# A change to a kernel

A Trainium2 kernel in Tile. Each change is traced through the code before it is run; then its result is given, and at the end why.

## The reference

~~~python
import math
import jax, jax.numpy as jnp
from jax import lax
import numpy as np
D_MODEL = 1024
BATCH = 1
SEQ = 2048
DEPTH = 1
D_CONV = 512
CONV_K = 3
N_HEADS = 8
HEAD_DIM = 64
D_ATTN = N_HEADS * HEAD_DIM
N_IDX_HEADS = 8
IDX_DIM = 64
TOPK_MAX = 256
Q_BLOCK = 128
N_BUCKETS = 32
MAX_EXACT = 16
MAX_DISTANCE = 128
D_FF = -(-8 * D_MODEL // (3 * 256)) * 256
EPS = 1e-6
PROJ_SIZES = (
    D_CONV, D_CONV, D_CONV,
    D_ATTN, HEAD_DIM, HEAD_DIM,
    N_IDX_HEADS * IDX_DIM, IDX_DIM,
    N_IDX_HEADS,
    D_MODEL, D_MODEL,
)
N_PROJ = int(sum(PROJ_SIZES))
PROJ_SPLITS = [int(v) for v in np.cumsum(PROJ_SIZES)[:-1]]
kernel_name = "hybrid_shortconv_dsa_gated_block"
def rms_norm(x, g):
    xf = x.astype(jnp.float32)
    y = xf * lax.rsqrt(jnp.mean(xf * xf, axis=-1, keepdims=True) + EPS)
    return (y * g.astype(jnp.float32)).astype(x.dtype)
def rel_bucket(dist):
    n = jnp.maximum(dist, 0)
    large = MAX_EXACT + (jnp.log(jnp.maximum(n, 1).astype(jnp.float32) / MAX_EXACT)
                         / math.log(MAX_DISTANCE / MAX_EXACT)
                         * (N_BUCKETS - MAX_EXACT)).astype(jnp.int32)
    large = jnp.minimum(large, N_BUCKETS - 1)
    return jnp.where(n < MAX_EXACT, n, large)
def short_conv_mixer(gate_b, gate_c, x_a, conv_w):
    u = gate_c * x_a
    rhs = conv_w[:, None, :].astype(u.dtype)
    y = lax.conv_general_dilated(u, rhs, window_strides=(1,), padding=[(CONV_K - 1, 0)],
                                 dimension_numbers=("NWC", "WIO", "NWC"),
                                 feature_group_count=D_CONV)
    return gate_b * y
def dsa_attention(q, k, v, iq, ik, iw, rel_bias):
    bsz, seq_len = q.shape[0], q.shape[1]
    k_top = min(TOPK_MAX, seq_len // 4)
    n_blk = seq_len // Q_BLOCK
    iw = iw * (N_IDX_HEADS ** -0.5 * IDX_DIM ** -0.5)
    s_pos = jnp.arange(seq_len, dtype=jnp.int32)
    t_blocks = s_pos.reshape(n_blk, Q_BLOCK)
    def to_blocks(a):
        return jnp.moveaxis(a.reshape(bsz, n_blk, Q_BLOCK, *a.shape[2:]), 1, 0)
    gather = jax.vmap(lambda arr, ind: arr[ind])
    def block_fn(args):
        q_b, iq_b, iw_b, t_b = args
        dots = jnp.einsum("bthd,bsd->bths", iq_b, ik)
        score = jnp.einsum("bth,bths->bts", iw_b, jax.nn.relu(dots)).astype(jnp.float32)
        causal = s_pos[None, :] <= t_b[:, None]
        score = jnp.where(causal[None], score, -jnp.inf)
        _, idx = lax.top_k(score, k_top)
        valid = idx <= t_b[None, :, None]
        k_sel = gather(k, idx)
        v_sel = gather(v, idx)
        logits = jnp.einsum("bthd,btkd->bhtk", q_b, k_sel).astype(jnp.float32) * (HEAD_DIM ** -0.5)
        bias = rel_bias[rel_bucket(t_b[None, :, None] - idx)]
        logits = logits + jnp.moveaxis(bias, -1, 1).astype(jnp.float32)
        logits = jnp.where(valid[:, None], logits, -jnp.inf)
        p = jax.nn.softmax(logits, axis=-1).astype(v.dtype)
        o = jnp.einsum("bhtk,btkd->bthd", p, v_sel)
        return o.reshape(bsz, Q_BLOCK, D_ATTN)
    out = lax.map(block_fn, (to_blocks(q), to_blocks(iq), to_blocks(iw), t_blocks))
    return jnp.moveaxis(out, 0, 1).reshape(bsz, seq_len, D_ATTN)
def setup_inputs(seed: int = 0) -> dict:
    key = jax.random.key(seed)
    ks = jax.random.split(key, 16)
    f32 = jnp.float32
    nrm = lambda k, shape, scale: jax.random.normal(k, shape, f32) * scale
    return {
        "x": nrm(ks[0], (BATCH, SEQ, D_MODEL), 1.0),
        "g_mix": 1.0 + nrm(ks[1], (DEPTH, D_MODEL), 0.02),
        "w_in": nrm(ks[2], (DEPTH, D_MODEL, N_PROJ), D_MODEL ** -0.5),
        "b_gate": nrm(ks[3], (DEPTH, 2 * D_MODEL), 0.02),
        "conv_w": nrm(ks[4], (DEPTH, CONV_K, D_CONV), CONV_K ** -0.5),
        "w_branch_a": nrm(ks[5], (DEPTH, D_CONV, D_MODEL), D_CONV ** -0.5),
        "w_branch_b": nrm(ks[6], (DEPTH, D_ATTN, D_MODEL), D_ATTN ** -0.5),
        "w_out": nrm(ks[7], (DEPTH, D_MODEL, D_MODEL), D_MODEL ** -0.5),
        "rel_bias": nrm(ks[8], (N_BUCKETS, N_HEADS), 0.5),
        "g_ffn": 1.0 + nrm(ks[9], (DEPTH, D_MODEL), 0.02),
        "w_ffn_gate": nrm(ks[10], (DEPTH, D_MODEL, D_FF), D_MODEL ** -0.5),
        "w_ffn_up": nrm(ks[11], (DEPTH, D_MODEL, D_FF), D_MODEL ** -0.5),
        "w_ffn_down": nrm(ks[12], (DEPTH, D_FF, D_MODEL), D_FF ** -0.5),
        "g_final": 1.0 + nrm(ks[13], (D_MODEL,), 0.02),
    }
def reference(x, g_mix, w_in, b_gate, conv_w, w_branch_a, w_branch_b, w_out, rel_bias,
              g_ffn, w_ffn_gate, w_ffn_up, w_ffn_down, g_final):
    bsz, seq_len, _ = x.shape
    for layer in range(DEPTH):
        h = rms_norm(x, g_mix[layer])
        proj = h @ w_in[layer]
        (c_b, c_c, c_x, q, k, v, iq, ik, iw, g_a, g_b) = jnp.split(proj, PROJ_SPLITS, axis=-1)
        y_a = short_conv_mixer(c_b, c_c, c_x, conv_w[layer]) @ w_branch_a[layer]
        attn = dsa_attention(q.reshape(bsz, seq_len, N_HEADS, HEAD_DIM), k, v,
                             iq.reshape(bsz, seq_len, N_IDX_HEADS, IDX_DIM), ik, iw, rel_bias)
        y_b = attn @ w_branch_b[layer]
        gates = jax.nn.sigmoid(jnp.concatenate([g_a, g_b], axis=-1) + b_gate[layer])
        merged = gates[..., :D_MODEL] * y_a + gates[..., D_MODEL:] * y_b
        x = x + merged @ w_out[layer]
        h2 = rms_norm(x, g_ffn[layer])
        x = x + (jax.nn.silu(h2 @ w_ffn_gate[layer]) * (h2 @ w_ffn_up[layer])) @ w_ffn_down[layer]
    return rms_norm(x, g_final)
_drawn_inputs = setup_inputs
def setup_inputs(seed=0):
    import zlib
    import numpy as np
    out = dict(_drawn_inputs(seed))
    spreads = {}
    factors = {'b_gate': 8.0, 'rel_bias': 3.096, 'g_ffn': 4.255, 'g_final': 2.743}
    for name, (base, spread) in spreads.items():
        noise = np.random.default_rng([zlib.crc32(name.encode()), seed]).standard_normal(out[name].shape)
        drawn = base * np.exp(spread * noise) if base else spread * noise
        out[name] = __import__('jax').numpy.asarray(drawn.astype(out[name].dtype))
    for name, factor in factors.items():
        out[name] = (out[name] * factor).astype(out[name].dtype)
    return out
~~~

## The kernel

This version passes the check below. Parts that the changes do not touch are left out, as marked.

~~~python
import math
from contextlib import ExitStack
import numpy as np
import concourse.bass as bass
import concourse.tile as tile
from concourse import mybir
from concourse.masks import make_identity
F32 = mybir.dt.float32
F32R = mybir.dt.float32r
BF16 = mybir.dt.bfloat16
F16 = mybir.dt.float16
I32 = mybir.dt.int32
U8 = mybir.dt.uint8
I8 = mybir.dt.int8
AF = mybir.ActivationFunctionType
ALU = mybir.AluOpType
PSUM = bass.MemoryType.PSUM
DRAM = bass.MemoryType.DRAM
P = 128
L = 2048
D = 1024
KT = D // P
NB = L // P
CH = 512
NC = L // CH
NH = 8
# ... lines 27 to 29 left out
NEG = -1e30
EPS = 1e-6
C_B, C_C, C_X, C_Q, C_K, C_IQ, C_IK, C_GA = 0, 512, 1024, 1536, 2048, 2176, 2688, 2760
NBUCKETS = 32
LOW = 1 << 20
def _mark(nc, label):
    MARKS.append((int(nc.get_next_instruction_name().split("-")[1]), label))
MARKS = []
def cut(n):
    blocks = n // P
    parts = -(-blocks // 4)
    out, s = [], 0
    for i in range(parts):
        w = (blocks - s + (parts - i) - 1) // (parts - i)
        out.append((s * P, w * P))
        s += w
    return out
def trunk_kernel(tc, x, g_mix, w_in, b_gate, conv_w, w_a, w_b, w_out, rel_bias,
# ... lines 48 to 50 left out
    const = root.enter_context(tc.tile_pool(name="const", bufs=1))
    dram = root.enter_context(tc.tile_pool(name="dram", bufs=1, space=DRAM))
    def pool(stack, name, bufs=1, **kw):
        return stack.enter_context(tc.tile_pool(name=name, bufs=bufs, reuse_waits="tile", **kw))
    IQ = [dram.tile([NH, P, CH], F32R, name=f"IQ{c}") for c in range(NC)]
    QS = [dram.tile([NH, P, CH], F32R, name=f"QS{c}") for c in range(NC)]
    KS = [dram.tile([2, P, CH], F32R, name=f"KS{c}") for c in range(NC)]
    VS = [dram.tile([4, P, P], F32R, name=f"VS{c}") for c in range(NC)]
    YT = [dram.tile([512, CH], F32, name=f"YT{c}") for c in range(NC)]
# ... lines 60 to 65 stand in the diff
    ones = const.tile([P, 64], F32, name="ones")
    nc.gpsimd.memset(ones, 1.0)
    nhalf = const.tile([P, 1], F32, name="nhalf")
    nc.gpsimd.memset(nhalf, -0.5)
    cmin = const.tile([P, P], F32, name="cmin")
    nc.gpsimd.memset(cmin, 3e38)
    nc.gpsimd.affine_select(out=cmin, in_=cmin, compare_op=ALU.is_ge, fill=-3e38, base=0,
                            pattern=[[-1, P]], channel_multiplier=1)
    cadd = const.tile([P, 2 * P], BF16, name="cadd")
# ... lines 75 to 77 left out
    vecT = const.tile([P, 28], F32, name="vecT")
    bg = const.tile([P, 16], F32, name="bg")
    sbound = const.tile([P, NB], F32, name="sbound")
    for b in range(NB):
        nc.gpsimd.memset(sbound[:, b:b + 1], 0.5 - (2 * TOPK - (b + 1) * P))
# ... lines 83 to 88 stand in the diff
    def split_w(hi, lo, raw, lo_eng):
        nc.scalar.activation(hi, raw, AF.Copy)
        lo_eng.tensor_tensor(lo, raw, hi.bitcast(F32), op=ALU.subtract)
    def rms_h(xt, h, gB, small, sq):
        ss = small.tile([P, 1], F32, name="ss", tag="ss", bufs=3)
        nc.scalar.activation(sq, xt, AF.Square, accum_out=ss)
        ms = small.tile([P, 1], F32, name="ms", tag="ms", bufs=3)
        nc.gpsimd.tensor_scalar(ms, ss, 1.0 / D, EPS, op0=ALU.mult, op1=ALU.add)
        rs = small.tile([P, 1], F32, name="rs", tag="rs", bufs=3)
        nc.gpsimd.tensor_tensor(rs, ms, nhalf, op=ALU.pow)
        nc.vector.scalar_tensor_tensor(h, xt, rs, gB, op0=ALU.mult, op1=ALU.mult)
    def transpose_h(h, hi, lo, pool_, tag, o):
        for kk in range(0, KT, 4):
            tp = pool_.tile([P, CH], F32, name=tag, tag=tag)
            for j in range(4):
                nc.tensor.transpose(tp[:, j * P:(j + 1) * P], h[:, (kk + j) * P:(kk + j + 1) * P], ident)
            tv = tp.rearrange("p (k t) -> p k t", k=4)
            nc.scalar.activation(hi[:, kk:kk + 4, o:o + P], tv, AF.Copy)
            nc.vector.tensor_tensor(lo[:, kk:kk + 4, o:o + P], tv, hi[:, kk:kk + 4, o:o + P].bitcast(F32),
                                    op=ALU.subtract)
    def mm3(ps, whi, wlo, xhi, xlo, start, stop):
        nc.tensor.matmul(ps, whi, xhi, start=start, stop=False)
        nc.tensor.matmul(ps, whi, xlo, start=False, stop=False)
        nc.tensor.matmul(ps, wlo, xhi, start=False, stop=stop)
    a_stack = ExitStack()
    hTp = pool(a_stack, "hTp")
    hThi, hTlo = [], []
    for c in range(NC):
        hThi.append(hTp.tile([P, KT, CH], F32R, name=f"hThi{c}"))
        hTlo.append(hTp.tile([P, KT, CH], F32R, name=f"hTlo{c}"))
    IKH = hTp.tile([P, L], F32R, name="IKH")
    IKL = hTp.tile([P, L], F32R, name="IKL")
    small = pool(a_stack, "smallA")
    wp = pool(a_stack, "wpA")
    fp = pool(a_stack, "fpA")
    tk = pool(a_stack, "tk", side="right")
    mmp = pool(a_stack, "mmA", bufs=4, space=PSUM)
    scp = pool(a_stack, "scA", bufs=3, space=PSUM)
    tpp = pool(a_stack, "tpA", bufs=1, space=PSUM)
    def load_win(c0, m):
        hi, lo = [], []
        for k0 in range(0, KT, 4):
            raw = wp.tile([P, 4, P], F32, name="raw", tag="raw", bufs=2)
            nc.sync.dma_start(out=raw[:, :, 0:m],
                              in_=w_in[0, k0 * P:(k0 + 4) * P, c0:c0 + m].rearrange("(k p) m -> p k m", p=P))
            hi.append(wp.tile([P, 4, P], F32R, name="whi", tag="whi", bufs=3))
            lo.append(wp.tile([P, 4, P], F32R, name="wlo", tag="wlo", bufs=3))
            split_w(hi[-1][:, :, 0:m], lo[-1][:, :, 0:m], raw[:, :, 0:m], nc.gpsimd)
        return hi, lo
    def proj(c0, m, evac, chunks=range(NC)):
        _mark(nc, f'proj{c0}')
        hi, lo = load_win(c0, m)
        for c in chunks:
            ps = mmp.tile([P, CH], F32, name="mm", tag="mm")
            for k in range(KT):
                mm3(ps[0:m], hi[k // 4][:, k % 4, 0:m], lo[k // 4][:, k % 4, 0:m], hThi[c][:, k, :], hTlo[c][:, k, :],
                    k == 0, k == KT - 1)
            evac(c, ps)
    def f2(shape=(P, CH), dtype=F32):
        return fp.tile(list(shape), dtype, name="f2", tag="f2", bufs=4)
# ... lines 149 to 153 left out
    def evac_ik(c, ps):
        cs = slice(c * CH, (c + 1) * CH)
# ... lines 156 to 158 left out
        tp = tpp.tile([P, CH], F32, name="tp", tag="tp")
# ... lines 160 to 174 left out
    def evac_kv(c, ps):
# ... lines 176 to 181 left out
        nc.scalar.copy(v[0:64], ps[64:128])
        tp = tpp.tile([P, CH], F32, name="tp", tag="tp")
        for j in range(4):
            nc.tensor.transpose(tp[:, j * 64:(j + 1) * 64], v[0:64, j * P:(j + 1) * P], ident[0:64, 0:64])
        vs = f2((P, 4, P), F32R)
        tv = tp[:, 0:256].rearrange("p (j d) -> p j d", d=64)
# ... lines 188 to 199 stand in the diff
                nc.tensor.matmul(sc[:, 0:w], iqb[:, h, :], IKL[:, s0:s0 + w], start=False, stop=True)
                r = tk.tile([P, CH], F32, name="r", tag="r", bufs=2)
# ... lines 202 to 219 stand in the diff
        neg = tiny("neg" + e, I32)
        nc.vector.tensor_scalar(neg, cnt, float(TOPK), -1.0, op0=ALU.is_lt, op1=ALU.mult)
        c = tiny("c" + e, I32)
        nc.vector.tensor_scalar(c, neg, 1 << 30, None, op0=ALU.bitwise_xor)
        for bit in range(30, 30 - bits, -1):
            cnt = count(ALU.is_ge, xs, c.bitcast(F32), n, e)
# ... lines 226 to 231 left out
    def refine(b, xs, n, c):
        e = "s"
# ... lines 234 to 246 stand in the diff
            nc.scalar.activation(g, sm, AF.Sign, bias=sbound[:, b:b + 1])
            if k < 23:
                n2 = tiny("nc", F32)
                nc.scalar.activation(n2, g, AF.Identity, scale=st[:, k:k + 1], bias=nc_)
# ... lines 251 to 254 left out
        nc.vector.scalar_tensor_tensor(up2, up, -1.0, nc_, op0=ALU.mult, op1=ALU.subtract)
        cnt = count(ALU.is_ge, xs, up2, n, e)
        dn = tiny("dn", F32)
        nc.vector.tensor_scalar(dn, cnt, float(TOPK), st[:, 22:23], op0=ALU.is_lt, op1=ALU.mult)
        r = tiny("res", F32)
        nc.vector.tensor_tensor(r, up2, dn, op=ALU.add)
        return r
    def topk(b, S, sign_engine):
        _mark(nc, f'topk{b}')
        n = (b + 1) * P
        e = "s" if sign_engine else "v"
        if sign_engine:
            thr = refine(b, S[:, 0:n], n, descend(S[:, 0:n], n, e, 8))
        else:
            thr = descend(S[:, 0:n], n, e, 31).bitcast(F32)
        cnt = count(ALU.is_gt, S[:, 0:n], thr, n, e)
        need = tiny("need" + e, F32)
        nc.vector.tensor_scalar(need, cnt, -1.0, float(TOPK), op0=ALU.mult, op1=ALU.add)
# ... lines 273 to 281 stand in the diff
            nc.vector.tensor_copy(prev, cs[:, w - 1:w])
            nc.vector.scalar_tensor_tensor(eq[:, 0:w], cs[:, 0:w], need, eq[:, 0:w], op0=ALU.is_le, op1=ALU.mult)
# ... lines 284 to 297 stand in the diff
        vecs = px.tile([28, P], F32, name="vecs")
        nc.sync.dma_start(out=vecs[0:16], in_=b_gate[0].rearrange("(r c) -> r c", c=P))
        nc.sync.dma_start(out=vecs[16:28], in_=conv_w[0].rearrange("j (r c) -> (j r) c", c=P))
        vp = tpp.tile([P, CH], F32, name="tp", tag="tp")
# ... lines 302 to 307 stand in the diff
                nc.sync.dma_start(out=xt, in_=x[0, i * P:(i + 1) * P, :])
                sq = px.tile([P, D], U8, name="sq", tag="sq", bufs=1)
                rms_h(xt, xt, gB, small, sq)
                transpose_h(xt, hThi[c], hTlo[c], scp, "sc", i % 4 * P)
            proj(C_IK, 72, evac_ik, (c,))
# ... lines 313 to 323 stand in the diff
            nc.scalar.activation(g, ps, AF.Tanh, bias=bg[:, j:j + 1], scale=0.5)
            nc.sync.dma_start(out=GT[c][j * P:(j + 1) * P, :], in_=g)
        return evac
    def conv_tile(ch):
# ... lines 328 to 334 stand in the diff
                nc.scalar.copy(U[:, o:o + CH], ps)
            def evac_x(c, ps):
                o = 2 + c % 2 * CH
                nc.vector.tensor_tensor(U[:, o:o + CH], ps, U[:, o:o + CH], op=ALU.mult)
            def evac_b(c, ps):
                y = f2()
# ... lines 341 to 345 left out
                nc.vector.tensor_tensor(y, ps, y, op=ALU.mult)
                nc.sync.dma_start(out=YT[c][ch * P:(ch + 1) * P, :], in_=y)
            cks = (2 * half, 2 * half + 1)
            proj(C_C + ch * P, P, evac_c, cks)
            proj(C_X + ch * P, P, evac_x, cks)
            if half == 0:
# ... lines 352 to 515 stand in the diff
                nc.gpsimd.tensor_tensor(ta, ta, tb, op=ALU.add)
                split_w(mg[i][0][:, j, :], mg[i][1][:, j, :], ta, nc.gpsimd)
        for tt in range(8):
            xt = x2p.tile([P, D], F32, name="x2", tag="x2", bufs=8)
# ... lines 520 to 570 stand in the diff
                ghi, glo = col_tile(w_g, f)
                uhi, ulo = col_tile(w_u, f)
                for i in range(2):
                    g = gup.tile([P, CH], F32, name="gu", tag="gu")
                    for k in range(KT):
                        mm3(g, ghi[:, k, :], glo[:, k, :], hT[i][0][:, k, :], hT[i][1][:, k, :], k == 0, k == KT - 1)
                    u = gup.tile([P, CH], F32, name="gu", tag="gu")
# ... lines 578 to 584 left out
                raw = raw4()
# ... lines 586 to 590 left out
            for tt in range(8):
                i, o = divmod(tt * P, CH)
                for n in range(2):
                    ns = slice(n * CH, (n + 1) * CH)
                    ps = dnp.tile([P, CH], F32, name="dn", tag="dn")
                    for e in range(2):
                        mm3(ps, hid[i][0][:, e, o:o + P], hid[i][1][:, e, o:o + P], wd[e][0][:, ns], wd[e][1][:, ns],
                            e == 0, e == 1)
                    nc.vector.scalar_tensor_tensor(x2[tt][:, ns], ps, 0.5, x2[tt][:, ns], op0=ALU.mult, op1=ALU.add)
        _mark(nc, f'F{half}')
        gF = raw4()
        nc.sync.dma_start(out=gF, in_=bcast(g_final))
        for tt in range(8):
            h = raw4()
            rms_h(x2[tt], h, gF, small, h)
# ... lines 606 to 612 stand in the diff
    large = 16 + (np.log(np.maximum(n, 1).astype(np.float32) / np.float32(16)) / np.float32(math.log(8.0))
                  * np.float32(16)).astype(np.int32)
    bucket = np.where(n < 16, n, np.minimum(large, NBUCKETS - 1))
    sel = np.zeros((NBUCKETS, 384), np.float32)
# ... lines 617 to 622 left out
def kernel(**inputs):
# ... lines 624 to 627 left out
    for name in _INS + ["bucket_selector"]:
        a = _bucket_selector() if name == "bucket_selector" else np.ascontiguousarray(inputs[name])
        arrays[f"in_{name}_dram"] = a
        args.append(nc.dram_tensor(f"in_{name}_dram", a.shape, mybir.dt.from_np(a.dtype), kind="ExternalInput").ap())
    args.append(nc.dram_tensor("out_0_dram", (1, L, D), F32, kind="ExternalOutput").ap())
# ... lines 633 to 636 left out
~~~

## The check

Each version is built for the chip and then run in the instruction-level simulator with its race detector on. The run must end, and the outputs must be finite and agree with the reference within bounds. A version can fail by a data race, a semaphore race, a deadlock, NaN or inf, wrong values, a read of memory that it has not written, or a refusal by the build. The simulator fills memory that was never written with NaN and refuses most reads of bytes that still belong to an earlier tile. Tile gives a tile its slot at its first write; tiles of one tag take their slots in the order in which the code first writes them, while other ready work may be reordered; a deadlock over slots is found when the kernel is built. The race detector takes semaphore waits and drains, with what follows from them, as order. Queue order serves between TensorE's matmuls and transposes, except in the row-tile case below; on another engine it does not order a compute instruction's write after an earlier compute instruction's read, whatever the distance. It also counts as data races, when nothing orders them, two engines on one PSUM bank and 32-partition quadrant, reads included; two matmuls from different row tiles of one tiling mode into one bank and quadrant; and two Pool instructions in which different Q7 cores both read or both write the same 16 partitions, the cores being counted from each operand's start partition. A wait on an engine's compute instruction covers its earlier compute instructions. Most reads of SBUF or PSUM bytes last written under another tensor's name are refused, padding included.

## Change 1, to the kernel above

~~~diff
--- before.py
+++ after.py
@@ -60,6 +60,7 @@
     AT = [dram.tile([512, CH], F32, name=f"AT{c}") for c in range(NC)]
     GT = [dram.tile([2 * D, CH], F32, name=f"GT{c}") for c in range(NC)]
     MS = [dram.tile([P, (b + 1) * P], BF16, name=f"MS{b}") for b in range(NB)]
+    SD = [dram.tile([P, (b + 1) * P], F32, name=f"SD{b}") for b in range(NB)]
     BS = dram.tile([P, NH, 384], F32, name="BS")
     ident = const.tile([P, P], F32, name="ident")
     make_identity(nc, ident)
@@ -83,6 +84,10 @@
     pows = const.tile([P, 24], F32, name="pows")
     for k in range(24):
         nc.gpsimd.memset(pows[:, k:k + 1], -(2.0 ** -(k + 1)))
+    zero = const.tile([P, 1], F32, name="zero")
+    nc.gpsimd.memset(zero, 0.0)
+    zerob = const.tile([P, 1], BF16, name="zerob")
+    nc.gpsimd.memset(zerob, 0.0)
     iwT = const.tile([P, NB, NH], F32, name="iwT")
     def bcast(ap):
         return bass.AP(ap.tensor, ap.offset, [[0, P], [1, D]])
@@ -188,12 +193,13 @@
         nc.scalar.activation(vs[:, :, 0:64], tv, AF.Copy)
         nc.vector.tensor_tensor(vs[:, :, 64:128], tv, vs[:, :, 0:64].bitcast(F32), op=ALU.subtract)
         nc.sync.dma_start(out=VS[c].rearrange("j p d -> p j d").bitcast(F32), in_=vs.bitcast(F32))
-    def score(b, S):
+    def score(b):
         _mark(nc, f'score{b}')
-        iqb = fp.tile([P, NH, P], F32R, name="iqb", tag="iqb", bufs=1)
+        iqb = fp.tile([P, NH, P], F32R, name="iqb", tag="iqu", bufs=1)
         c, o = divmod(b * P, CH)
         nc.gpsimd.dma_start(out=iqb, in_=IQ[c][:, :, o:o + P].rearrange("h p t -> p h t"))
         for s0, w in cut((b + 1) * P):
+            acc = tk.tile([P, CH], F32, name="acc", tag="acc", bufs=2)
             for h in range(NH):
                 sc = scp.tile([P, CH], F32, name="sc", tag="sc")
                 nc.tensor.matmul(sc[:, 0:w], iqb[:, h, :], IKH[:, s0:s0 + w], start=True, stop=False)
@@ -202,18 +208,21 @@
                 nc.scalar.activation(r[:, 0:w], sc[:, 0:w], AF.Relu)
                 wv = iwT[:, b, h:h + 1]
                 if h == 0:
-                    nc.vector.tensor_scalar(S[:, s0:s0 + w], r[:, 0:w], wv, None, op0=ALU.mult)
+                    nc.vector.tensor_scalar(acc[:, 0:w], r[:, 0:w], wv, None, op0=ALU.mult)
                 else:
-                    nc.vector.scalar_tensor_tensor(S[:, s0:s0 + w], r[:, 0:w], wv, S[:, s0:s0 + w],
+                    nc.vector.scalar_tensor_tensor(acc[:, 0:w], r[:, 0:w], wv, acc[:, 0:w],
                                                    op0=ALU.mult, op1=ALU.add)
-        d = S[:, b * P:(b + 1) * P]
-        nc.vector.tensor_tensor(d, d, cmin, op=ALU.min)
+            if s0 + w == (b + 1) * P:
+                nc.vector.tensor_tensor(acc[:, w - P:w], acc[:, w - P:w], cmin, op=ALU.min)
+            nc.sync.dma_start(out=SD[b][:, s0:s0 + w], in_=acc[:, 0:w])
+    TK = {"p": tk, "len": 8 * P}
     def tiny(name, dtype, bufs=2):
-        return tk.tile([P, 1], dtype, name=name, tag="t_" + name, bufs=bufs)
+        return TK["p"].tile([P, 1], dtype, name=name, tag="t_" + name, bufs=bufs)
     def count(op, xs, thr, n, e):
-        junk = (tk if e == "v" else tkb).tile([P, L], I8, name="junk" + e, tag="junk" + e, bufs=1)
+        junk = TK["p"].tile([P, TK["len"]], I8, name="junk" + e, tag="junk" + e, bufs=1)
         cnt = tiny("cnt" + e, F32)
-        nc.vector.tensor_scalar(junk[:, 0:n], xs, thr, None, op0=op, op1=ALU.add, accum_out=cnt)
+        nc.vector.scalar_tensor_tensor(junk[:, 0:n], xs, thr, zerob.broadcast_to([P, n]), op0=op, op1=ALU.bypass,
+                                       accum_out=cnt)
         return cnt
     def descend(xs, n, e, bits):
         cnt = count(ALU.is_ge, xs, 0.0, n, e)
@@ -234,13 +243,13 @@
         E = tiny("E", I32, 1)
         nc.vector.tensor_scalar(E, c, 0x7F800000, None, op0=ALU.bitwise_and)
         E = E.bitcast(F32)
-        st = tk.tile([P, 24], F32, name="st", tag="st", bufs=1)
+        st = TK["p"].tile([P, 24], F32, name="st", tag="st", bufs=1)
         nc.vector.tensor_scalar(E, E, 2.0 ** -126, None, op0=ALU.max)
         nc.vector.tensor_scalar(st, pows, E, None, op0=ALU.mult)
         nc_ = tiny("nc", F32)
         nc.vector.tensor_scalar(nc_, c.bitcast(F32), -1.0, None, op0=ALU.mult)
         for k in range(1, 24):
-            sg = tkb.tile([P, L], I8, name="junks", tag="junks", bufs=1)
+            sg = TK["p"].tile([P, TK["len"]], I8, name="junks", tag="junks", bufs=1)
             sm = tiny("sm", F32)
             nc.scalar.activation(sg[:, 0:n], xs, AF.Sign, bias=nc_, accum_out=sm)
             g = tiny("g", F32)
@@ -273,9 +282,9 @@
         prev = 0.0
         for s0, w in cut(n):
             sl = S[:, s0:s0 + w]
-            eq = tk.tile([P, CH], BF16, name="eq", tag="eq", bufs=1)
-            cs = tk.tile([P, CH], F16, name="cs", tag="cs", bufs=1)
-            mk = tk.tile([P, CH], BF16, name="mk", tag="mk", bufs=1)
+            eq = TK["p"].tile([P, CH], BF16, name="eq", tag="eq", bufs=1)
+            cs = TK["p"].tile([P, CH], F16, name="cs", tag="cs", bufs=1)
+            mk = TK["p"].tile([P, CH], BF16, name="mk", tag="mk", bufs=1)
             nc.vector.tensor_scalar(eq[:, 0:w], sl, thr, None, op0=ALU.is_equal)
             nc.vector.tensor_tensor_scan(cs[:, 0:w], eq[:, 0:w], eq[:, 0:w], prev, ALU.add, ALU.bypass)
             prev = tiny("last" + e, F32)
@@ -284,14 +293,12 @@
             nc.vector.scalar_tensor_tensor(eq[:, 0:w], sl, thr, eq[:, 0:w], op0=ALU.is_gt, op1=ALU.add)
             nc.scalar.activation(mk[:, 0:w], eq[:, 0:w], AF.Copy, scale=-NEG, bias=NEG)
             nc.sync.dma_start(out=MS[b][:, s0:s0 + w], in_=mk[:, 0:w])
-    def index_block(b):
-        if b % 2:
-            S = tk.tile([P, L], F32, name="SA", tag="SA", bufs=1)
-        else:
-            S = tkb.tile([P, 15 * P], F32, name="SB", tag="SB", bufs=1)
-        score(b, S)
+    def select_block(b, sign_engine):
         with tc.high_priority(offset=-LOW):
-            topk(b, S, b % 2 == 0)
+            tag = "SB" if sign_engine else "SA"
+            S = TK["p"].tile([P, TK["len"]], F32, name=tag, tag=tag, bufs=1)
+            nc.sync.dma_start(out=S[:, 0:(b + 1) * P], in_=SD[b])
+            topk(b, S, sign_engine)
     with tc.tile_pool(name="px", bufs=1, side="right") as px:
         gB = px.tile([P, D], F32, name="gB")
         nc.sync.dma_start(out=gB, in_=bcast(g_mix[0]))
@@ -302,6 +309,18 @@
         nc.tensor.transpose(vp[:, 0:28], vecs, ident[0:28, 0:28])
         nc.vector.tensor_copy(vecT, vp[:, 0:28])
         nc.vector.tensor_scalar(bg, vp[:, 0:16], 0.5, None, op0=ALU.mult)
+        rbt = px.tile([NBUCKETS, NH], F32, name="rbt")
+        nc.sync.dma_start(out=rbt, in_=rel_bias)
+        oht = px.tile([NBUCKETS, 384], F32, name="oht")
+        nc.sync.dma_start(out=oht, in_=onehot)
+        rbb = fp.tile([NBUCKETS, NH, P], F32, name="rbb", tag="iqu", bufs=1)
+        nc.vector.tensor_copy(rbb, rbt[:, :, None].broadcast_to([NBUCKETS, NH, P]))
+        for h in range(NH):
+            bp = mmp.tile([P, CH], F32, name="mm", tag="mm")
+            nc.tensor.matmul(bp[:, 0:384], rbb[:, h, :], oht, start=True, stop=True)
+            bsb = f2()
+            nc.scalar.copy(bsb[:, 0:384], bp[:, 0:384])
+            nc.sync.dma_start(out=BS[:, h, :], in_=bsb[:, 0:384])
         for c in range(NC):
             for i in range(4 * c, 4 * c + 4):
                 xt = px.tile([P, D], F32, name="xt", tag="xt", bufs=2)
@@ -313,11 +332,13 @@
             for j in range(4):
                 proj(C_IQ + j * P, P, evac_heads(j, IQ, 1.0), (c,))
             proj(C_K, P, evac_kv, (c,))
-    tkb = pool(a_stack, "tkb", side="right")
-    for b in range(2, NB):
-        index_block(b)
+    for b in range(2, 6):
+        score(b)
+    for b in range(2, 8):
+        select_block(b, False)
     for j in range(4):
         proj(C_Q + j * P, P, evac_heads(j, QS, 0.125))
+        score(6 + j)
     def evac_gate(j):
         def evac(c, ps):
             g = f2()
@@ -328,7 +349,7 @@
         carry = small.tile([P, 2], F32, name="carry", tag="carry", bufs=2)
         nc.gpsimd.memset(carry, 0.0)
         for half in range(2):
-            U = tkb.tile([P, 2 + 2 * CH], F32, name="U", tag="U", bufs=1)
+            U = fp.tile([P, 2 + 2 * CH], F32, name="U", tag="iqu", bufs=1)
             nc.vector.tensor_copy(U[:, 0:2], carry)
             def evac_c(c, ps):
                 o = 2 + c % 2 * CH
@@ -352,164 +373,164 @@
                 carry = small.tile([P, 2], F32, name="carry", tag="carry", bufs=2)
                 nc.vector.tensor_copy(carry, U[:, 2 * CH:2 * CH + 2])
             proj(C_B + ch * P, P, evac_b, cks)
+    for j in range(6):
+        proj(C_GA + j * P, P, evac_gate(j))
+        score(10 + j)
     for ch in range(4):
         conv_tile(ch)
-        for j in range(4 * ch, 4 * ch + 4):
-            proj(C_GA + j * P, P, evac_gate(j))
+    for j in range(6, 16):
+        proj(C_GA + j * P, P, evac_gate(j))
     a_stack.close()
-    b_stack = ExitStack()
-    _mark(nc, 'B0')
-    kvp = pool(b_stack, "kvB")
-    ap = pool(b_stack, "apB")
-    lgp = pool(b_stack, "lgB", bufs=2, space=PSUM)
-    tpb = pool(b_stack, "tpB", bufs=2, space=PSUM)
-    pvp = pool(b_stack, "pvB", bufs=1, space=PSUM)
-    rp = pool(b_stack, "rB", bufs=1, space=PSUM)
-    biasT = kvp.tile([P, NH, 256], F32, name="biasT")
-    zero = kvp.tile([P, 1], F32, name="zero")
-    nc.gpsimd.memset(zero, 0.0)
-    KH = kvp.tile([P, L], F32R, name="KH")
-    KL = kvp.tile([P, L], F32R, name="KL")
-    V = kvp.tile([P, NB, P], F32R, name="V")
-    rbt = kvp.tile([NBUCKETS, NH], F32, name="rbt")
-    nc.sync.dma_start(out=rbt, in_=rel_bias)
-    oht = kvp.tile([NBUCKETS, 384], F32, name="oht")
-    nc.sync.dma_start(out=oht, in_=onehot)
-    rbb = ap.tile([NBUCKETS, NH, P], F32, name="rbb", tag="q", bufs=2)
-    nc.vector.tensor_copy(rbb, rbt[:, :, None].broadcast_to([NBUCKETS, NH, P]))
-    for h in range(NH):
-        bp = lgp.tile([P, 2 * CH], F32, name="lg", tag="lg")
-        nc.tensor.matmul(bp[:, 0:384], rbb[:, h, :], oht, start=True, stop=True)
-        bsb = ap.tile([P, 2 * CH], F32, name="MB", tag="MB", bufs=4)
-        nc.scalar.copy(bsb[:, 0:384], bp[:, 0:384])
-        nc.sync.dma_start(out=BS[:, h, :], in_=bsb[:, 0:384])
-    bsr = BS[:]
-    nc.sync.dma_start(out=biasT,
-                      in_=bass.AP(bsr.tensor, bsr.offset + 127, [[NH * 384 - 1, P], [384, NH], [1, 256]]))
-    for c in range(NC):
-        nc.gpsimd.dma_start(out=KH[:, c * CH:(c + 1) * CH], in_=KS[c][0])
-        nc.gpsimd.dma_start(out=KL[:, c * CH:(c + 1) * CH], in_=KS[c][1])
-        nc.gpsimd.dma_start(out=V[:, 4 * c:4 * c + 4, :], in_=VS[c].rearrange("j p d -> p j d"))
-    def attend(b):
-        _mark(nc, f'attend{b}')
-        n = (b + 1) * P
-        c, o = divmod(b * P, CH)
-        q = ap.tile([P, NH, P], F32R, name="q", tag="q", bufs=2)
-        nc.gpsimd.dma_start(out=q, in_=QS[c][:, :, o:o + P].rearrange("h p t -> p h t"))
-        if b < 2:
-            Mt = cadd[:, 2 * P - n:]
-        else:
-            Mt = ap.tile([P, L], BF16, name="Mt", tag="Mt", bufs=2)
-            nc.sync.dma_start(out=Mt[:, 0:n], in_=MS[b])
-        cuts = [0] + list(range(CH if 0 < n % (2 * CH) < 2 * P < n else 2 * CH, n, 2 * CH)) + [n]
-        spans = [(s0, s1 - s0) for s0, s1 in zip(cuts, cuts[1:])]
-        lw = spans[-1][1]
-        near = min(lw, 2 * P)
-        far = lw - near
-        MBs = [ap.tile([P, 2 * CH], F32, name="MB", tag="MB", bufs=4) for _ in range(2)]
-        if far:
-            for MB in MBs:
-                nc.gpsimd.tensor_tensor(MB[:, 0:far], Mt[:, n - lw:n - near], zero.broadcast_to([P, far]), op=ALU.add)
-        for hg in range(2):
-            Ps = []
-            sums = ap.tile([P, 4], F32, name="sums", tag="sums", bufs=3)
-            for hh in range(4):
-                h = 4 * hg + hh
-                MB = MBs[h % 2]
-                nc.gpsimd.tensor_tensor(MB[:, far:lw], Mt[:, n - near:n], biasT[:, h, 2 * P - near:], op=ALU.add)
-                pr = ap.tile([P, L], F32, name="pr", tag="pr", bufs=9)
-                mx = ap.tile([P, 2], F32, name="mx", tag="mx", bufs=6)
-                for i, (s0, w) in enumerate(spans):
-                    lg = lgp.tile([P, 2 * CH], F32, name="lg", tag="lg")
-                    for o2 in range(0, w, CH):
-                        e2 = min(o2 + CH, w)
-                        nc.tensor.matmul(lg[:, o2:e2], q[:, h, :], KH[:, s0 + o2:s0 + e2], start=True, stop=False)
-                        nc.tensor.matmul(lg[:, o2:e2], q[:, h, :], KL[:, s0 + o2:s0 + e2], start=False, stop=True)
-                    m = MB[:, 0:w] if i == len(spans) - 1 else Mt[:, s0:s0 + w]
-                    nc.vector.tensor_tensor_reduce(pr[:, s0:s0 + w], lg[:, 0:w], m, 1.0, -3e38, ALU.add, ALU.max,
-                                                   mx[:, i:i + 1])
-                nm = ap.tile([P, 3], F32, name="nm", tag="nm", bufs=6)
-                nc.vector.tensor_scalar(nm[:, 0:len(spans)], mx[:, 0:len(spans)], -1.0, None, op0=ALU.mult,
-                                        op1=ALU.min, accum_out=nm[:, 2:3])
-                nc.scalar.activation(pr[:, 0:n], pr[:, 0:n], AF.Exp, bias=nm[:, 2:3], accum_out=sums[:, hh:hh + 1])
-                Ps.append(pr)
-            rec = ap.tile([P, 4], F32, name="rec", tag="rec", bufs=3)
-            nc.vector.reciprocal(rec, sums)
-            diag = ap.tile([P, 4, P], F32, name="diag", tag="diag", bufs=2)
-            nc.gpsimd.tensor_tensor(diag, ident[:, None, :].broadcast_to([P, 4, P]),
-                                    rec[:, :, None].broadcast_to([P, 4, P]), op=ALU.mult)
-            R = rp.tile([P, CH], F32, name="R", tag="R")
-            nc.tensor.matmul(R[0:64], ones, diag.rearrange("p h t -> p (h t)"), start=True, stop=True)
-            pv = pvp.tile([P, CH], F32, name="pv", tag="pv")
-            for sb in range(b + 1):
-                tp = tpb.tile([P, CH], F32, name="tpb", tag="tpb")
+    tkc = ExitStack()
+    TK["p"], TK["len"] = pool(tkc, "tkc", side="right"), L
+    for b in (8, 11, 12, 15):
+        select_block(b, False)
+    for b in (9, 10, 13, 14):
+        select_block(b, True)
+    def attention(half):
+        _mark(nc, f'B{half}')
+        b_stack = ExitStack()
+        LH = (half + 1) * 1024
+        kvp = pool(b_stack, f"kv{half}")
+        ap = pool(b_stack, f"ap{half}")
+        lgp = pool(b_stack, f"lg{half}", bufs=2, space=PSUM)
+        tpb = pool(b_stack, f"tpb{half}", bufs=3, space=PSUM)
+        pvp = pool(b_stack, f"pv{half}", bufs=1, space=PSUM)
+        biasT = kvp.tile([P, NH, 256], F32, name="biasT")
+        KH = kvp.tile([P, LH], F32R, name="KH")
+        KL = kvp.tile([P, LH], F32R, name="KL")
+        V = kvp.tile([P, LH // P, P], F32R, name="V")
+        for c in range(LH // CH):
+            nc.gpsimd.dma_start(out=KH[:, c * CH:(c + 1) * CH], in_=KS[c][0])
+            nc.gpsimd.dma_start(out=KL[:, c * CH:(c + 1) * CH], in_=KS[c][1])
+            nc.gpsimd.dma_start(out=V[:, 4 * c:4 * c + 4, :], in_=VS[c].rearrange("j p d -> p j d"))
+        bsr = BS[:]
+        nc.sync.dma_start(out=biasT,
+                          in_=bass.AP(bsr.tensor, bsr.offset + 127, [[NH * 384 - 1, P], [384, NH], [1, 256]]))
+        def attend(b):
+            _mark(nc, f'attend{b}')
+            n = (b + 1) * P
+            c, o = divmod(b * P, CH)
+            q = ap.tile([P, NH, P], F32R, name="q", tag="q", bufs=2)
+            nc.gpsimd.dma_start(out=q, in_=QS[c][:, :, o:o + P].rearrange("h p t -> p h t"))
+            if b < 2:
+                Mt = cadd[:, 2 * P - n:]
+            else:
+                Mt = ap.tile([P, LH], BF16, name="Mt", tag="Mt", bufs=2)
+                nc.sync.dma_start(out=Mt[:, 0:n], in_=MS[b])
+            cuts = [0] + list(range(CH if 0 < n % (2 * CH) < 2 * P < n else 2 * CH, n, 2 * CH)) + [n]
+            spans = [(s0, s1 - s0) for s0, s1 in zip(cuts, cuts[1:])]
+            lw = spans[-1][1]
+            near = min(lw, 2 * P)
+            far = lw - near
+            MBs = [ap.tile([P, 2 * CH], F32, name="MB", tag="MB", bufs=4) for _ in range(2)]
+            if far:
+                for MB in MBs:
+                    nc.gpsimd.tensor_tensor(MB[:, 0:far], Mt[:, n - lw:n - near], zero.broadcast_to([P, far]), op=ALU.add)
+            for hg in range(2):
+                Ps = []
+                sums = ap.tile([P, 4], F32, name="sums", tag="sums", bufs=3)
                 for hh in range(4):
-                    nc.tensor.transpose(tp[:, hh * P:(hh + 1) * P], Ps[hh][:, sb * P:(sb + 1) * P], ident)
-                ph = ap.tile([P, CH], F32R, name="ph", tag="ph", bufs=3)
-                pl = ap.tile([P, CH], F32R, name="pl", tag="pl", bufs=3)
-                nc.scalar.activation(ph, tp, AF.Copy)
-                nc.vector.tensor_tensor(pl, tp, ph.bitcast(F32), op=ALU.subtract)
-                nc.tensor.matmul(pv, V[:, sb, :], ph, start=sb == 0, stop=False)
-                nc.tensor.matmul(pv, V[:, sb, :], pl, start=False, stop=sb == b)
-            t1 = ap.tile([64, CH], F32, name="t1", tag="t1", bufs=2)
-            nc.scalar.copy(t1, pv[64:128])
-            t2 = ap.tile([64, CH], F32, name="t2", tag="t2", bufs=2)
-            nc.scalar.copy(t2, pv[0:64])
-            nc.gpsimd.tensor_tensor(t2, t2, t1, op=ALU.add)
-            nc.vector.tensor_tensor(t2, R[0:64], t2, op=ALU.mult)
-            nc.sync.dma_start(out=AT[c].rearrange("(h d) t -> d h t", d=64)[:, 4 * hg:4 * hg + 4, o:o + P],
-                              in_=t2.rearrange("d (h t) -> d h t", h=4))
-    for b in range(NB):
-        attend(b)
-    b_stack.close()
-    mc = ExitStack()
-    small = pool(mc, "smallC")
-    x2p = pool(mc, "x2p")
-    bigp = pool(mc, "bigp", bufs=4)
-    gup = pool(mc, "gup", bufs=4, space=PSUM)
-    dnp = pool(mc, "dnp", bufs=3, space=PSUM)
-    tpc = pool(mc, "tpc", bufs=1, space=PSUM)
-    def big_tile(name):
-        return bigp.tile([P, KT, CH], F32R, name=name, tag="big")
+                    h = 4 * hg + hh
+                    MB = MBs[h % 2]
+                    nc.gpsimd.tensor_tensor(MB[:, far:lw], Mt[:, n - near:n], biasT[:, h, 2 * P - near:], op=ALU.add)
+                    pr = ap.tile([P, LH], F32, name="pr", tag="pr", bufs=9)
+                    mx = ap.tile([P, 2], F32, name="mx", tag="mx", bufs=6)
+                    for i, (s0, w) in enumerate(spans):
+                        lg = lgp.tile([P, 2 * CH], F32, name="lg", tag="lg")
+                        for o2 in range(0, w, CH):
+                            e2 = min(o2 + CH, w)
+                            nc.tensor.matmul(lg[:, o2:e2], q[:, h, :], KH[:, s0 + o2:s0 + e2], start=True, stop=False)
+                            nc.tensor.matmul(lg[:, o2:e2], q[:, h, :], KL[:, s0 + o2:s0 + e2], start=False, stop=True)
+                        m = MB[:, 0:w] if i == len(spans) - 1 else Mt[:, s0:s0 + w]
+                        nc.vector.tensor_tensor_reduce(pr[:, s0:s0 + w], lg[:, 0:w], m, 1.0, -3e38, ALU.add, ALU.max,
+                                                       mx[:, i:i + 1])
+                    nm = ap.tile([P, 3], F32, name="nm", tag="nm", bufs=6)
+                    nc.vector.tensor_scalar(nm[:, 0:len(spans)], mx[:, 0:len(spans)], -1.0, None, op0=ALU.mult,
+                                            op1=ALU.min, accum_out=nm[:, 2:3])
+                    nc.scalar.activation(pr[:, 0:n], pr[:, 0:n], AF.Exp, bias=nm[:, 2:3], accum_out=sums[:, hh:hh + 1])
+                    Ps.append(pr)
+                rec = ap.tile([P, 4], F32, name="rec", tag="rec", bufs=3)
+                nc.vector.reciprocal(rec, sums)
+                diag = ap.tile([P, 4, P], F32, name="diag", tag="diag", bufs=2)
+                nc.gpsimd.tensor_tensor(diag, ident[:, None, :].broadcast_to([P, 4, P]),
+                                        rec[:, :, None].broadcast_to([P, 4, P]), op=ALU.mult)
+                pv = pvp.tile([P, CH], F32, name="pv", tag="pv")
+                for sb in range(b + 1):
+                    tp = tpb.tile([P, CH], F32, name="tpb", tag="tpb")
+                    for hh in range(4):
+                        nc.tensor.transpose(tp[:, hh * P:(hh + 1) * P], Ps[hh][:, sb * P:(sb + 1) * P], ident)
+                    ph = ap.tile([P, CH], F32R, name="ph", tag="ph", bufs=4)
+                    pl = ap.tile([P, CH], F32R, name="pl", tag="pl", bufs=4)
+                    nc.scalar.activation(ph, tp, AF.Copy)
+                    nc.vector.tensor_tensor(pl, tp, ph.bitcast(F32), op=ALU.subtract)
+                    nc.tensor.matmul(pv, V[:, sb, :], ph, start=sb == 0, stop=False)
+                    nc.tensor.matmul(pv, V[:, sb, :], pl, start=False, stop=sb == b)
+                R = tpb.tile([P, CH], F32, name="tpb", tag="tpb")
+                nc.tensor.matmul(R[0:64], ones, diag.rearrange("p h t -> p (h t)"), start=True, stop=True)
+                t1 = ap.tile([64, CH], F32, name="t1", tag="t1", bufs=2)
+                nc.scalar.copy(t1, pv[64:128])
+                t2 = ap.tile([64, CH], F32, name="t2", tag="t2", bufs=2)
+                nc.scalar.copy(t2, pv[0:64])
+                nc.gpsimd.tensor_tensor(t2, t2, t1, op=ALU.add)
+                nc.vector.tensor_tensor(t2, R[0:64], t2, op=ALU.mult)
+                nc.sync.dma_start(out=AT[c].rearrange("(h d) t -> d h t", d=64)[:, 4 * hg:4 * hg + 4, o:o + P],
+                                  in_=t2.rearrange("d (h t) -> d h t", h=4))
+        for b in range(8 * half, 8 * half + 8):
+            attend(b)
+        b_stack.close()
     for half in (0, 1):
+        attention(half)
+        mc = ExitStack()
+        small = pool(mc, f"smallC{half}")
+        bigp = pool(mc, f"bigp{half}", bufs=4)
+        x2p = pool(mc, f"x2p{half}")
+        gup = pool(mc, f"gup{half}", bufs=4, space=PSUM)
+        dnp = pool(mc, f"dnp{half}", bufs=4, space=PSUM)
+        def big_tile(name):
+            return bigp.tile([P, KT, CH], F32R, name=name, tag="big")
         x2 = []
         chs = (2 * half, 2 * half + 1)
         _mark(nc, f'M{half}')
         ms = ExitStack()
         mw = pool(ms, f"mw{half}")
         mi = pool(ms, f"mi{half}")
+        def raw4():
+            return mi.tile([P, 2, CH], F32, name="raw4", tag="raw4", bufs=2)
         yo = []
         for c in chs:
             four = []
             for src in (YT[c], AT[c]):
-                hi = mi.tile([P, 4, CH], F32R, name="y8", tag="y8", bufs=8)
-                lo = mi.tile([P, 4, CH], F32R, name="y8", tag="y8", bufs=8)
+                hi, lo = [], []
                 for k0 in (0, 2):
-                    raw = mi.tile([P, 2, CH], F32, name="raw4", tag="raw4", bufs=3)
+                    raw = raw4()
                     nc.sync.dma_start(out=raw, in_=src[k0 * P:(k0 + 2) * P, :].rearrange("(k p) t -> p k t", p=P))
-                    split_w(hi[:, k0:k0 + 2, :], lo[:, k0:k0 + 2, :], raw, nc.vector)
+                    for dst in (hi, lo):
+                        dst.append(x2p.tile([P, 2, CH], F32R, name="y4", tag="x2", bufs=8) if src is YT[c] else
+                                   mi.tile([P, 2, CH], F32R, name="o4", tag="o4", bufs=12))
+                    split_w(hi[-1], lo[-1], raw, nc.vector)
                 four += [hi, lo]
             yo.append(four)
         mg = [(big_tile("mghi"), big_tile("mglo")) for _ in chs]
         for j in range(KT):
             w4 = []
             for w in (w_a, w_b):
-                raw = mw.tile([P, 4, P], F32, name="raw2", tag="raw2", bufs=3)
+                raw = mw.tile([P, 4, P], F32, name="raw2", tag="raw2", bufs=2)
                 nc.sync.dma_start(out=raw, in_=w[0, :, j * P:(j + 1) * P].rearrange("(k p) m -> p k m", p=P))
-                hi = mw.tile([P, 4, P], F32R, name="wab", tag="wab", bufs=8)
-                lo = mw.tile([P, 4, P], F32R, name="wab", tag="wab", bufs=8)
+                hi = mw.tile([P, 4, P], F32R, name="wab", tag="wab", bufs=6)
+                lo = mw.tile([P, 4, P], F32R, name="wab", tag="wab", bufs=6)
                 split_w(hi, lo, raw, nc.gpsimd)
                 w4 += [hi, lo]
             for i, c in enumerate(chs):
                 ya = gup.tile([P, CH], F32, name="gu", tag="gu")
                 for k in range(4):
-                    mm3(ya, w4[0][:, k, :], w4[1][:, k, :], yo[i][0][:, k, :], yo[i][1][:, k, :], k == 0, k == 3)
+                    mm3(ya, w4[0][:, k, :], w4[1][:, k, :], yo[i][0][k // 2][:, k % 2, :], yo[i][1][k // 2][:, k % 2, :], k == 0, k == 3)
                 yb = gup.tile([P, CH], F32, name="gu", tag="gu")
                 for k in range(4):
-                    mm3(yb, w4[2][:, k, :], w4[3][:, k, :], yo[i][2][:, k, :], yo[i][3][:, k, :], k == 0, k == 3)
-                ta = mw.tile([P, CH], F32, name="ta", tag="ta", bufs=4)
+                    mm3(yb, w4[2][:, k, :], w4[3][:, k, :], yo[i][2][k // 2][:, k % 2, :], yo[i][3][k // 2][:, k % 2, :], k == 0, k == 3)
+                ta = mw.tile([P, CH], F32, name="ta", tag="ta", bufs=3)
                 nc.sync.dma_start(out=ta, in_=GT[c][j * P:(j + 1) * P, :])
-                tb = mw.tile([P, CH], F32, name="ta", tag="ta", bufs=4)
+                tb = mw.tile([P, CH], F32, name="ta", tag="ta", bufs=3)
                 nc.sync.dma_start(out=tb, in_=GT[c][D + j * P:D + (j + 1) * P, :])
                 nc.vector.scalar_tensor_tensor(ta, ta, 1.0, ya, op0=ALU.add, op1=ALU.mult)
                 nc.vector.scalar_tensor_tensor(tb, tb, 1.0, yb, op0=ALU.add, op1=ALU.mult)
@@ -520,51 +541,55 @@
             t0 = half * 1024 + tt * P
             nc.sync.dma_start(out=xt, in_=x[0, t0:t0 + P, :])
             x2.append(xt)
+        gB = mi.tile([P, D], F32, name="gB")
+        nc.sync.dma_start(out=gB, in_=bcast(g_ffn[0]))
+        hT = []
+        def norm_transpose(tt):
+            i, o = divmod(tt * P, CH)
+            if o == 0:
+                hT.append((big_tile("h2hi"), big_tile("h2lo")))
+            h = raw4().rearrange("p a b -> p (a b)")
+            rms_h(x2[tt], h, gB, small, h)
+            transpose_h(h, hT[i][0], hT[i][1], gup, "gu", o)
         for n in range(2):
             ns = slice(n * CH, (n + 1) * CH)
             wo = []
-            for k0 in (0, 4):
-                hi = mi.tile([P, 4, CH], F32R, name="y8", tag="y8", bufs=8)
-                lo = mi.tile([P, 4, CH], F32R, name="y8", tag="y8", bufs=8)
-                for kk in (0, 2):
-                    raw = mi.tile([P, 2, CH], F32, name="raw4", tag="raw4", bufs=3)
-                    r0 = (k0 + kk) * P
-                    nc.sync.dma_start(out=raw, in_=w_out[0, r0:r0 + 2 * P, ns].rearrange("(k p) m -> p k m", p=P))
-                    split_w(hi[:, kk:kk + 2, :], lo[:, kk:kk + 2, :], raw, nc.vector)
+            for k0 in range(0, KT, 2):
+                hi = mi.tile([P, 2, CH], F32R, name="o4", tag="o4", bufs=12)
+                lo = mi.tile([P, 2, CH], F32R, name="o4", tag="o4", bufs=12)
+                raw = raw4()
+                nc.sync.dma_start(out=raw, in_=w_out[0, k0 * P:(k0 + 2) * P, ns].rearrange("(k p) m -> p k m", p=P))
+                split_w(hi, lo, raw, nc.vector)
                 wo.append((hi, lo))
             for tt in range(8):
                 i, o = divmod(tt * P, CH)
                 ps = dnp.tile([P, CH], F32, name="dn", tag="dn")
                 for k in range(KT):
-                    whi, wlo = wo[k // 4]
-                    mm3(ps, mg[i][0][:, k, o:o + P], mg[i][1][:, k, o:o + P], whi[:, k % 4, :], wlo[:, k % 4, :],
+                    whi, wlo = wo[k // 2]
+                    mm3(ps, mg[i][0][:, k, o:o + P], mg[i][1][:, k, o:o + P], whi[:, k % 2, :], wlo[:, k % 2, :],
                         k == 0, k == KT - 1)
                 nc.vector.scalar_tensor_tensor(x2[tt][:, ns], ps, 0.5, x2[tt][:, ns], op0=ALU.mult, op1=ALU.add)
+                if n == 1 and tt >= 4:
+                    norm_transpose(tt - 4)
+        for tt in range(4, 8):
+            norm_transpose(tt)
         ms.close()
         _mark(nc, f'C{half}')
         cs = ExitStack()
         cw = pool(cs, f"cw{half}")
         ci = pool(cs, f"ci{half}")
-        gB = cw.tile([P, D], F32, name="gBf")
-        nc.sync.dma_start(out=gB, in_=bcast(g_ffn[0]))
-        hT = [(big_tile("h2hi"), big_tile("h2lo")) for _ in chs]
         def raw4():
             return cw.tile([P, D], F32, name="raw4", tag="raw4", bufs=3)
-        for tt in range(8):
-            h = raw4()
-            rms_h(x2[tt], h, gB, small, h)
-            i, o = divmod(tt * P, CH)
-            transpose_h(h, hT[i][0], hT[i][1], tpc, "tp", o)
         def col_tile(w, f):
             raw = raw4().rearrange("p (k m) -> p k m", k=KT)
             nc.sync.dma_start(out=raw, in_=w[0, :, f * P:(f + 1) * P].rearrange("(k p) m -> p k m", p=P))
-            hi = cw.tile([P, KT, P], F32R, name="wgu", tag="wgu", bufs=7)
-            lo = cw.tile([P, KT, P], F32R, name="wgu", tag="wgu", bufs=7)
+            hi = cw.tile([P, KT, P], F32R, name="wgu", tag="wgu", bufs=6)
+            lo = cw.tile([P, KT, P], F32R, name="wgu", tag="wgu", bufs=6)
             split_w(hi, lo, raw, nc.gpsimd)
             return hi, lo
         for fpair in range(NF // 2):
-            hid = [(ci.tile([P, 2, CH], F32R, name="hid", tag="hid", bufs=6),
-                    ci.tile([P, 2, CH], F32R, name="hid", tag="hid", bufs=6)) for _ in chs]
+            hid = [(ci.tile([P, 2, CH], F32R, name="hid", tag="hid", bufs=4),
+                    ci.tile([P, 2, CH], F32R, name="hid", tag="hid", bufs=4)) for _ in chs]
             wd = []
             for e in range(2):
                 f = 2 * fpair + e
@@ -606,7 +631,9 @@
             t0 = half * 1024 + tt * P
             nc.sync.dma_start(out=out[0, t0:t0 + P, :], in_=h)
         cs.close()
-    mc.close()
+        mc.close()
+        if half == 0:
+            tkc.close()
     root.close()
 def _bucket_selector():
     n = np.arange(384)
~~~

### Trace

1. The diff, hunk by hunk.
   - New DRAM tiles `SD[b]`, [128, (b+1)*128] F32.
   - New const tiles `zero` and `zerob`.
   - `score(b)` loses its `S` argument. It sums into `acc` (tk, tag acc, 2 bufs) and stores to `SD[b]`. `iqb` moves to tag iqu.
   - `TK` holds the current pool and length. `tiny`, `count`, `st`, `sg`, `eq`, `cs` and `mk` use it. `count` becomes a `scalar_tensor_tensor` with `zerob`.
   - `index_block` becomes `select_block`, which loads S from `SD[b]`.
   - The bias table (`rbt`, `oht`, `rbb`, `BS`) moves into the px block.
   - The main sequence of scores, selections and projections is reordered. `U` moves to tag iqu.
   - Selections 8 to 15 run in a new right-side pool `tkc`.
   - Attention is split by half, and R takes a tpb slot.
   - The merge phase gets new tags (x2 for y4, o4), `norm_transpose`, and PSUM gup 4 + dnp 4.
   - wgu, hid, wab and ta get fewer buffers. The close order changes.

2. `score` takes its spans from `cut`. For b=2, `cut(384)` gives one span (0, 384). For b=6, n=896 is 7 blocks in 2 parts: (0, 512) and (512, 384). For b=15 there are four spans of 512. Each span writes acc[:, 0:w] at h=0 and adds for h=1 to 7. The diagonal is the last 128 columns of the span with `s0 + w == (b + 1) * P`, so `acc[:, w - P:w]` matches the old slice. The DMA stores exactly SD[b][:, s0:s0+w], and together the spans cover the whole of SD[b]. The store is sound.

3. Is the new `count` legal? xs is F32 in SBUF, thr is [P,1] or 0.0, and `zerob` is a BF16 broadcast in SBUF. All start at partition 0, so the two SBUF inputs share a quadrant and the Trainium skill's hang for two inputs in different quadrants does not arise. With bypass, the result is the 0/1 comparison, and the accumulator sums it. Counts reach at most 2048, which fp32 holds exactly. `zerob` is written by the memset before use. Nothing fails here.

4. Are the tile lengths enough? While `TK["len"]` is 8*128 = 1024, the blocks are 2 to 7 and the largest n is 1024, so b=7 fits exactly. After `TK["p"], TK["len"] = pool(tkc...), L`, the blocks are 8 to 15 and n is at most 2048. The junk and S tiles fit.

5. Who writes `SD[b]` before `select_block(b)` reads it? The sequence after px is:
   - `for b in range(2, 6): score(b)` writes SD[2], SD[3], SD[4], SD[5].
   - `for b in range(2, 8): select_block(b, False)` reads SD[2] through SD[7].
   - `for j in range(4): proj(...); score(6 + j)` writes SD[6], SD[7], SD[8], SD[9].
   - `for j in range(6): ... score(10 + j)` writes SD[10] through SD[15].

   First trip, b=2: score(2) precedes it in the code, so the load of S waits for the store. Trip b=5: the same. Trip b=6: `nc.sync.dma_start(out=S[:, 0:(b + 1) * P], in_=SD[b])` reads 896 columns of SD[6], and the only writer, score(6), is traced later. Trip b=7: it reads 1024 columns of SD[7], whose writer is score(7), also later.

6. Could the negative priority in `tc.high_priority(offset=-LOW)` push the load behind the score? Tile takes dependencies from traced access order. A read traced before a write becomes a write that waits on the read, not the reverse. The offset alters only the choice among ready instructions. The load of SD[6] has no producer, and the later stores of score(6) must wait for that load as write-after-read. No schedule can place the data before the read.

7. Could anything else have filled SD[6]? The tile is created in the const section by `SD = [dram.tile(...)]`, under its own name, with bufs=1, and score is its only writer. px writes BS, IQ, KS, VS and constants, none of them SD. The bytes were never written, so the load meets the simulator's NaN fill or a refusal of the unwritten read. The old code had no such gap, because `index_block` ran score(b) immediately before topk(b).

8. Later selections: blocks 8, 11, 12, 15, 9, 10, 13, 14 come after `a_stack.close()`, when score(8) to score(15) have been traced. They are ordered correctly. The fault is confined to 6 and 7, whose masks `attend(6)` and `attend(7)` consume.

9. Tag iqu, one slot: the rbb, iqb and U uses are sequential in code. U's last reader, in evac_b or the carry copy, precedes the next U, and no score is interleaved inside `conv_tile`. No cycle is found.

10. Space in phase A. The changed parts before were tk 4096+8192+2048+3072+96 (st), tkb 7680+2048+4104 and iqb 4096, together 35432 bytes plus both sets of tiny tags. After, they are tk 16384, iqu 4104, and px 4096+512+8192+1024+32+1536 = 15392, together 35880, with only the "v" tiny tags live. The 448-byte growth and the two small consts are of the order of the dropped "s" tags, so no overflow shows.

11. Space in merge half 0: bigp 65536, x2 32768, mi 8192+49152+4096, mw 4096+12288+6144, tkc 23552. The sum is 205824 bytes, leaving about 7,000 of about 212,800 for const, small and tiny tiles. The visible ones come to roughly 4 to 5 KB. PSUM is 4+3+1 banks in attention and 4+4 in merge, which is 8 each.

12. Big slots: mg takes four. `norm_transpose(0)` is traced after tt=4 at n=1, when the last reads of mg[0] (tt=3) are already traced, so hT[0] gets those two slots. hT[1] comes after tt=7. x2[0] has both column halves by then. The eight y4 tiles release the x2 slots after j=7, before the xt loads need them. o4 holds 8 of 12. No deadlock appears.

13. R in tpb: it is first written after the sb loop, in a tag with three slots. The vector multiply reads R and SBUF t2, so only one PSUM input. This is legal.

14. Weighing: every other place closes. The reads of SD[6] and SD[7] precede their only writers in program order on every schedule, and they are met in phase A before any output exists. The expected failure is a read of memory never written. NaN further on or a builder complaint would be only other faces of the same defect.

Verdict before the run: it reads memory that it has not written, or goes out of bounds (chance of passing: 3 in 100).

### Result

The version produced NaN or inf.

~~~text
NonfiniteError: SD6_110 has 114688 nan elements, 100%
~~~

## Trying a fix

Steps 5 to 7 found it. `SD6_110` is `SD[6]`, and its 114688 NaN elements are 128 * 896, the whole tile that `select_block(6, False)` loads before `score(6)` is traced. `SD[7]` has the same fault. Both selections must follow their scores, so each moves directly behind its `score(6 + j)`.

~~~diff
--- before.py
+++ after.py
@@ -335,9 +335,11 @@
     for b in range(2, 6):
         score(b)
-    for b in range(2, 8):
+    for b in range(2, 6):
         select_block(b, False)
     for j in range(4):
         proj(C_Q + j * P, P, evac_heads(j, QS, 0.125))
         score(6 + j)
+        if j < 2:
+            select_block(6 + j, False)
     def evac_gate(j):
         def evac(c, ps):
~~~

Blocks 2 to 5 are selected as before, and 6 and 7 now load `SD` after all spans are stored, so the load depends on those stores. Both still run in `tk` with length 1024, before `a_stack.close()`. No tile, buffer or byte is added, and each tag keeps its block order. The remaining risk is a race or wrong value later in the reordered phases, which the NaN stop may have hidden. Chance of passing: 85 in 100.

The patched version passed the check.

The pass confirms that blocks 6 and 7 now load written scores, and that nothing behind the NaN stop fails the check; the patched version was not run on a chip. The patch cures the fault: it restores the missing producer and adds no wait beyond it. It gives up only tracing the selections of 6 and 7 ahead of the Q projections; the DRAM split and the new pools stay. No other read of `SD` precedes its score.

## Why change 1 failed

The deciding rule is Tile's tracking of dependencies by traced accesses: a read with no write traced before it has no producer, and the later write waits on the read instead.

The kernel before the change was protected because `index_block` ran `score(b, S)` directly before `topk`.

A chip would be harmed too: the code would select keys for blocks 6 and 7 from whatever HBM held. That is not run.

The trace in hindsight. The forecast was right about the place and the cause, but not about the kind of failure: the run reported NaN. Step 5 decided it by listing the scores and selections in code order, and step 6 closed the escape that the priority offset might reorder a read behind its writer. Recounted: `cut(896)` gives 512 and 384; phase A goes from 35432 to 35880 bytes, a growth of 448; the merge sum is 205824, leaving about 7,000 of about 212,800. Those hold. The patched version leaves the lines of steps 9 to 13 as they were and passes, so no overflow, slot deadlock or PSUM fault arises there under the check. Steps 10 and 11 estimated the small tiles partly from left-out lines. The trace named SD[7] as a second place, and the patched version mends it too; a version with that place alone was not run.

To carry over. When a change splits a fused produce-and-consume step into two loops that meet in stored tiles, in DRAM or on chip, list the indices each loop covers in code order and check that every index read has its write traced earlier.
